# A change to a kernel

A Trainium2 kernel in Tile. Each change is traced through the code before it is run; then its result is given, and at the end why.

## The inputs

From the reference program:

~~~python
D_MODEL = 2048
BATCH = 1
SEQ = 256
DEPTH = 1
CHUNK = 64
EPS = 1e-6
M_WIDTH = D_MODEL // 2
M_HEADS = 4
M_HEAD_DIM = M_WIDTH // M_HEADS
CONV_WIDTH = 4
S_WIDTH = D_MODEL // 4
S_GROUP = 16
S_GROUPS = S_WIDTH // S_GROUP
S_STATE = 64
STEP_MIN = 1e-3
STEP_MAX = 1e-1
N_BRANCH = 2
IN_COLS = 2 * M_WIDTH + S_WIDTH + N_BRANCH * D_MODEL
FFN_HIDDEN = ((-(-8 * D_MODEL // 3) + 255) // 256) * 256
kernel_name = 'hybrid_mlstm_s5_gated_block'
_first_inputs = setup_inputs
_narrow_inputs = setup_inputs
~~~

The reference program's inputs, by name, type and shape:

~~~text
x: float32 [1, 256, 2048]
norm_mix_g: float32 [1, 2048]
w_in: float32 [1, 2048, 6656]
conv_w: float32 [1, 4, 1024]
conv_b: float32 [1, 1024]
w_q: float32 [1, 4, 256, 256]
w_k: float32 [1, 4, 256, 256]
w_v: float32 [1, 4, 256, 256]
w_if: float32 [1, 3072, 8]
b_if: float32 [1, 8]
mh_norm_g: float32 [1, 1024]
skip: float32 [1, 1024]
w_up_m: float32 [1, 1024, 2048]
s5_a_re: float32 [1, 32, 64]
s5_a_im: float32 [1, 32, 64]
s5_log_step: float32 [1, 32]
s5_b_re: float32 [1, 32, 64, 16]
s5_b_im: float32 [1, 32, 64, 16]
s5_c_re: float32 [1, 32, 16, 64]
s5_c_im: float32 [1, 32, 16, 64]
s5_d: float32 [1, 512]
w_glu: float32 [1, 512, 512]
b_glu: float32 [1, 512]
w_up_s: float32 [1, 512, 2048]
b_gate: float32 [1, 4096]
w_out: float32 [1, 2048, 2048]
norm_ffn_g: float32 [1, 2048]
w_ffn_gate: float32 [1, 2048, 5632]
w_ffn_up: float32 [1, 2048, 5632]
w_ffn_down: float32 [1, 5632, 2048]
norm_final_g: float32 [2048]
~~~

## The kernel

This version passes the check below. Parts that the changes do not touch are left out, as marked.

~~~python
import math
from contextlib import ExitStack
import numpy as np
import concourse.bass as bass
import concourse.tile as tile
from concourse import mybir
from concourse._compat import with_exitstack
F32 = mybir.dt.float32
F32R = mybir.dt.float32r
I32 = mybir.dt.int32
AF = mybir.ActivationFunctionType
ALU = mybir.AluOpType
ADD, SUB, MUL, MAX, MIN = ALU.add, ALU.subtract, ALU.mult, ALU.max, ALU.min
P = 128
T = 256
D = 2048
MW = 1024
SW = 512
HID = 5632
EPS = 1e-6
MAGIC = 12582912.0
BIG = -float(2.0**100)
PV = {}
# ... lines 24 to 30 left out
NPV = _o
ORDER = (4, 0, 1, 9, 10, "v", 11, "q", 12, "k", 2, 3, 5, 6, 7, 8)
PACE = [(0,24,1.0),(24,80,0.1),(80,140,0.5)]
PEB = 2.0
L1, L2, EB = (4, 4, 0.5)
NTAIL = 5
SQ = 3
GLU = 3
SLACK = 0.3
@with_exitstack
def block_kernel(ctx: ExitStack, tc: tile.TileContext, d, out):
    nc = tc.nc
    V, A, PE = nc.vector, nc.scalar, nc.tensor
    cp = ctx.enter_context(tc.tile_pool(name="cp", bufs=1))
    wp = ctx.enter_context(tc.tile_pool(name="wp", bufs=4))
    up = ctx.enter_context(tc.tile_pool(name="up", bufs=1))
    tp = ctx.enter_context(tc.tile_pool(name="tp", bufs=6))
    pp = ctx.enter_context(tc.tile_pool(name="pp", bufs=1, space=bass.MemoryType.PSUM))
    NRAW, NHI = (3, 3)
    NU8, NU16, NU32, NT2, NM2 = (10, 2, 1, 3, 4)
    uid = [0]
    def nm(s):
        uid[0] += 1
        return f"{s}_{uid[0]}"
    def u8(shape, dt=F32, name="u"):
        return up.tile(shape, dt, tag="u8", name=nm(name), bufs=NU8)
    def u16(shape, dt=F32, name="U"):
        return up.tile(shape, dt, tag="u16", name=nm(name), bufs=NU16)
    def u32(shape, dt=F32, name="W"):
        return up.tile(shape, dt, tag="u32", name=nm(name), bufs=NU32)
    def t2(shape=(P, 512), dt=F32, name="t"):
        return tp.tile(list(shape), dt, tag="t2k", name=nm(name), bufs=NT2)
    def m2(shape=(P, 512), dt=F32, name="m"):
        return tp.tile(list(shape), dt, tag="m2k", name=nm(name), bufs=NM2)
    def acc_tile():
        return pp.tile([P, 512], F32, tag="acc", name=nm("acc"), bufs=4)
    def aux():
        return pp.tile([P, 512], F32, tag="aux", name=nm("aux"), bufs=4)
    def TS(o, i, s1, s2=None, op0=MUL, op1=None):
        if op1 is None:
            return V.tensor_scalar(o, i, s1, None, op0=op0)
        return V.tensor_scalar(o, i, s1, s2, op0=op0, op1=op1)
    def TT(o, a, b, op):
        return V.tensor_tensor(o, a, b, op=op)
    def STT(o, a, s, b, op0, op1, **kw):
        return V.scalar_tensor_tensor(out=o, in0=a, scalar=s, in1=b, op0=op0, op1=op1, **kw)
    def mm(o, l, r, start, stop):
        return PE.matmul(o, l, r, start=start, stop=stop, skip_group_check=True)
    def f(ap):
        return ap.bitcast(F32)
    pv = cp.tile([P, NPV], F32, name="pv")
    nc.sync.dma_start(pv, d["pv"])
    def pvs(n, i=None, w=1):
        a, b = PV[n]
        if i is None:
            return pv[:, a:b]
        return pv[:, a + i : a + i + w]
    cst = cp.tile([P, 5 * 128 + 2], F32, name="cst")
    ident = cst[:, 0:128]
    upper = cst[:, 128:256]
    lower = cst[:, 256:384]
    ones = cst[:, 384:514]
    maskf = cst[:, 514:642]
    identr = cp.tile([P, 128], F32R, name="identr")
    maskr = cp.tile([P, 128], F32R, name="maskr")
    wif = cp.tile([P, 24, 8], F32, name="wif")
    blocks = []
    def add_mat(name, nchunk, nkp, fn_maker, order=None):
        for n in order if order is not None else range(nchunk):
            for kp in range(nkp):
                blocks.append((d[name][n, kp], fn_maker, (n, kp)))
    raws, splits = {}, {}
    wdma = [None]
    def emit_dma(i):
        if i < len(blocks):
            if i == 3:
                raw = u32([P, 1024], name="raw")
            elif FFN0 + 4 <= i < len(blocks) - NTAIL - 4 and i % 4 == 3:
                raw = u8([P, 1024], name="raw")
            else:
                raw = wp.tile([P, 1024], F32, tag="raw", name=nm("raw"), bufs=NRAW)
            wdma[0] = nc.sync.dma_start(raw, blocks[i][0]).ins
            raws[i] = raw
    def emit_split(i):
        if i < len(blocks):
            raw = raws.pop(i)
            if i >= len(blocks) - NTAIL:
                hl = u8([P, 2, 1024], F32R, name="hl")
                hi, lo = hl[:, 0], hl[:, 1]
            else:
                hi = wp.tile([P, 1024], F32R, tag="hi", name=nm("hi"), bufs=NHI)
                lo = wp.tile([P, 1024], F32R, tag="lo", name=nm("lo"), bufs=NHI)
            A.copy(hi, raw)
            TT(lo, raw, f(hi), SUB)
            splits[i] = (hi, lo)
    def o2_block(acc, lhs, kts, hi, lo, first, last):
        n = len(kts)
        for q, kt in enumerate(kts):
            h = hi[:, q * 512 : (q + 1) * 512]
            l = lo[:, q * 512 : (q + 1) * 512]
            for tt in range(2):
                xh, xl = lhs(kt, tt)
                mm(acc[tt], xh, h, first and q == 0, False)
                mm(acc[tt], xh, l, False, False)
                mm(acc[tt], xl, h, False, last and q == n - 1)
    def lhs_of(hts, lts, per):
        def g(kt, tt):
            a, b = divmod(kt, per)
            s = slice(tt * 128, (tt + 1) * 128)
            return hts[a][:, b, s], lts[a][:, b, s]
        return g
    gens = []
    class Gen:
        def __init__(self, it):
            self.it = it
            self.done = False
            self.ok = 0
            gens.append(self)
        def step(self):
            if self.done:
                return None
            try:
                return next(self.it)
            except StopIteration:
                self.done = True
                return None
        def until(self, key):
            idle = 0
            while key not in state:
                c = self.step()
                idle = 0 if c else idle + 1
                if idle > 4:
                    raise RuntimeError(key)
# ... lines 164 to 197 left out
    def rstd(o, ms, tag):
        w = ms.shape[-1]
        rc = cp.tile([P, w], F32, name=nm("rc"))
        V.reciprocal(rc, ms)
        A.activation(o, rc, AF.Sqrt)
        STT(rc, o, -0.5, ms, MUL, MUL)
        TT(rc, rc, o, MUL)
        STT(o, rc, 1.5, o, ADD, MUL)
    def dve_exp(o, x, w):
        tmp = cp.tile([P, 4, w], F32, name=nm("ex"))
        ib = cp.tile([P, 2, w], I32, name=nm("ei"))
# ... lines 209 to 225 left out
    def s5_gen():
        W = 16
        sm = cp.tile([P, 28, W], F32, name="s5sm")
        sv = lambda i: sm[:, i, :]
        step, er, th, c_, s_, z, q, k, b0, fl, b1, t1, t2_ = (sv(i) for i in range(13))
        ar, ai, fr, fi, am1, inv = (sv(i) for i in range(13, 19))
        sp = u8([P, 2048], name="s5sp")
        pw = sp[:, 0:512].rearrange("p (a b c) -> p a b c", a=2, b=16)
        E = sp[:, 512:1024].rearrange("p (a b c) -> p a b c", a=2, b=16)
        cbd = sp[:, 1024:2048].rearrange("p (a b c) -> p a b c", a=16, b=2)
        nc.gpsimd.memset(cbd, 0.0)
        yield 0.1
        TS(t1, pvs("ls"), -104.0, 88.0, MAX, MIN)
# ... lines 239 to 301 left out
        bx = lambda a: a.unsqueeze(2).broadcast_to([P, 16, 16])
        ta = m2([P, 16, 16])
        tb = m2([P, 16, 16])
        for ri in range(2):
            TT(ta, cc_[:, ri], bx(fr), MUL)
            TT(tb, cc_[:, 1 - ri], bx(fi), MUL)
            for g in range(2):
                ps_ = slice(g * 64, g * 64 + 64)
                o = cbd[ps_, :, ri, g * 16 : g * 16 + 16]
                if ri == 0:
                    TT(o, ta[ps_], tb[ps_], SUB)
                else:
                    STT(o, ta[ps_], -1.0, tb[ps_], MUL, SUB)
            yield 1.6
        state["cbd"] = 1
        while "u" not in state:
            yield 0
        yield 0.01, 0, 1
        uT = s5["ud"]
        bT = s5["bT"]
        bu = u32([P, 2, 16, 256], name="bu")
        for ct in range(4):
            pss = [aux() for _ in range(4)]
            for ri in range(2):
                for jj in range(4):
                    rs = slice(32 * jj, 32 * jj + 32)
                    mm(pss[jj][:, ri * 256 : ri * 256 + 256], bT[rs, ct, ri, :], uT[rs, ct, :], True, True)
            for jj in range(4):
                A.copy(bu[:, :, 4 * ct + jj, :], pss[jj].rearrange("p (r t) -> p r t", r=2))
            yield 0.05, 1.3, 1
        state["bu"] = 1
        V.tensor_copy(pw[:, 0, :, 0], ar)
        V.tensor_copy(pw[:, 1, :, 0], ai)
        n = 1
        while n < 16:
            sr = pw[:, 0, :, 0:n]
            si = pw[:, 1, :, 0:n]
            mr = pw[:, 0, :, n - 1].unsqueeze(2).broadcast_to([P, 16, n])
            mi = pw[:, 1, :, n - 1].unsqueeze(2).broadcast_to([P, 16, n])
            ta = m2([P, 16, n])
            TT(ta, si, mi, MUL)
            TT(pw[:, 0, :, n : 2 * n], sr, mr, MUL)
            TT(pw[:, 0, :, n : 2 * n], pw[:, 0, :, n : 2 * n], ta, SUB)
            TT(ta, si, mr, MUL)
            TT(pw[:, 1, :, n : 2 * n], sr, mi, MUL)
            TT(pw[:, 1, :, n : 2 * n], pw[:, 1, :, n : 2 * n], ta, ADD)
            n *= 2
            yield 0.9
        yield 0.01, 0, L2
        X = bu.rearrange("p r j (q c) -> p r j q c", c=16)
        bc2 = lambda a: a.unsqueeze(1).unsqueeze(3).broadcast_to([P, 2, 16, 16])
        stm = u8([P, 2, 1024], name="stm")
        for tau in range(1, 16):
            pr = X[:, :, :, tau - 1, :]
            cu = X[:, :, :, tau, :]
            ta, tb = (stm[:, k, 0:512].rearrange("p (r j c) -> p r j c", r=2, j=16) for k in range(2))
            TT(ta, pr, bc2(ar), MUL)
            TT(tb, pr, bc2(ai), MUL)
            yield 1.2
            TT(cu, cu, ta, ADD)
            TT(cu[:, 0], cu[:, 0], tb[:, 1], SUB)
            TT(cu[:, 1], cu[:, 1], tb[:, 0], ADD)
            yield 1.3
        state["scan"] = 1
        for ri in range(2):
            V.tensor_copy(E[:, ri], X[:, ri, :, 15, :])
        ta, tb = (stm[:, k, 0:32].rearrange("p (r j) -> p r j", r=2) for k in range(2))
        a16r = pw[:, 0, :, 15].unsqueeze(1).broadcast_to([P, 2, 16])
        a16i = pw[:, 1, :, 15].unsqueeze(1).broadcast_to([P, 2, 16])
        yield 0.8
        for c in range(1, 16):
            TT(ta, E[:, :, :, c - 1], a16r, MUL)
            TT(tb, E[:, :, :, c - 1], a16i, MUL)
            TT(E[:, :, :, c], E[:, :, :, c], ta, ADD)
            TT(E[:, 0, :, c], E[:, 0, :, c], tb[:, 1], SUB)
            TT(E[:, 1, :, c], E[:, 1, :, c], tb[:, 0], ADD)
            if c % 3 == 0:
                yield 1.2
        state["E"] = 1
        ud = s5["ud"]
        def y_mm(jq):
            ps_ = aux()
            for ri in range(2):
                for jj in range(4):
                    j = 4 * jq + jj
                    mm(ps_[32 * jj : 32 * jj + 32, 0:256], cbd[:, j, ri, :], bu[:, ri, j, :], ri == 0, ri == 1)
            STT(ud[:, jq, :], ud[:, jq, :], pvs("s5d", jq), ps_[:, 0:256], MUL, ADD)
        def gelu(h):
            y = ud[:, 2 * h : 2 * h + 2, :]
            t = t2().rearrange("p (a b) -> p a b", a=2)
            A.activation(t, y, AF.Square)
            TS(t, t, 0.044715, 1.0, MUL, ADD)
            TT(t, t, y, MUL)
            A.activation(t, t, AF.Tanh, scale=math.sqrt(2.0 / math.pi))
            STT(t, t, 1.0, y, ADD, MUL)
            A.activation(
                y.rearrange("p a (c q) -> p a c q", q=16),
                t.rearrange("p a (q c) -> p a c q", c=16),
                AF.Copy,
                scale=0.5,
            )
        for jq in range(4):
            js = slice(4 * jq, 4 * jq + 4)
            sh = [P, 4, 16, 15]
            pb = [pw[:, ri, js, :].unsqueeze(3).broadcast_to(sh) for ri in range(2)]
            eb = [E[:, ri, js, 0:15].unsqueeze(2).broadcast_to(sh) for ri in range(2)]
            ta, tb = (stm[:, k, 0:960].rearrange("p (j q c) -> p j q c", j=4, c=15) for k in range(2))
            o = [X[:, ri, js, :, 1:16] for ri in range(2)]
            for ri in range(2):
                TT(ta, pb[0], eb[ri], MUL)
                TT(tb, pb[1], eb[1 - ri], MUL)
                yield 2.1
                TT(o[ri], o[ri], ta, ADD)
                TT(o[ri], o[ri], tb, ADD if ri else SUB)
                yield 2.1
                if jq and not ri:
                    y_mm(jq - 1)
                    yield 0.45, 1.3
            if jq == 2:
                gelu(0)
                yield 1.9
        state["fix"] = 1
        yield 0.01, 0, 1
        y_mm(3)
        yield 0.45, 1.3
        gelu(1)
        yield 1.9, 0, 1
        ygT = ud
        s5["sgt"] = u8([P, 4, 256], name="sgt")
        ghl = u8([P, 2, 4, 256], F32R, name="ghl")
        gh, gl = ghl[:, 0], ghl[:, 1]
        for hh in range(2):
            v2 = lambda a: a[:, 2 * hh : 2 * hh + 2, :].rearrange("p a b -> p (a b)")
            A.copy(v2(gh), v2(ygT))
            TT(v2(gl), v2(ygT), f(v2(gh)), SUB)
            yield 0.7
        s5["yg"] = (ygT, gh, gl)
        state["yg"] = 1
        while "glu" not in state:
            yield 0
        sg = s5["sg"]
        yh, yl = gh, gl
        for hh in range(2):
            fl2 = lambda a: a[:, 2 * hh : 2 * hh + 2, :].rearrange("p a b -> p (a b)")
            TT(fl2(ygT), fl2(ygT), fl2(sg), MUL)
            A.copy(fl2(yh), fl2(ygT))
            TT(fl2(yl), fl2(ygT), f(fl2(yh)), SUB)
        s5["y"] = (yh, yl)
        state["ys"] = 1
        yield 2.2
    ml = {}
    def ml_gen():
        while "xm" not in state:
            yield 0
        yield 0.01, 0, 1
        xm = ml["xm"]
        xmT = u8([P, 8, 256], name="xmT")
        xcT = u8([P, 8, 256], name="xcT")
        ml["xcT"] = xcT
        for c2 in range(4):
            ps_ = aux()
            for cc in range(2):
                for tt in range(2):
                    ct = 2 * c2 + cc
                    c = (cc * 2 + tt) * 128
                    PE.transpose(ps_[:, c : c + 128], xm[:, tt, ct * 128 : ct * 128 + 128], ident)
            A.copy(xmT[:, 2 * c2 : 2 * c2 + 2, :].rearrange("p a b -> p (a b)"), ps_)
            for cc in range(2):
                ct = 2 * c2 + cc
                y = xcT[:, ct, :]
                A.activation(y, xmT[:, ct, :], AF.Identity, scale=pvs("cw", 24 + ct), bias=pvs("cb", ct))
                for k in range(3):
                    s = 3 - k
                    STT(y[:, s:], xmT[:, ct, 0 : 256 - s], pvs("cw", 8 * k + ct), y[:, s:], MUL, ADD)
            yield 2.45, 0.45, 1
        xmh = u8([P, 8, 256], F32R, name="xmh")
        xml = u8([P, 8, 256], F32R, name="xml")
        for hh in range(2):
            sl = slice(4 * hh, 4 * hh + 4)
            fl2 = lambda a: a[:, sl, :].rearrange("p a b -> p (a b)")
            A.copy(fl2(xmh), fl2(xmT))
            TT(fl2(xml), fl2(xmT), f(fl2(xmh)), SUB)
            yield 1.1
        ml["xm2"] = (xmh, xml)
        state["xm2"] = 1
        while "v" not in state:
            yield 0
        yield 0.01, 0, 1
        state["xc"] = 1
        vT = ml["v"]
        vk = u16([P, 2, 2048], name="vk")
        ml["vk"] = vk
        vtok = vk[:, 0].rearrange("p (a b) -> p a b", a=2)
        for st in range(2):
            for e4 in range(2):
                ps_ = aux()
                for e in range(4):
                    PE.transpose(ps_[:, e * 128 : e * 128 + 128], vT[:, e4 * 4 + e, st * 128 : st * 128 + 128], ident)
                A.copy(vtok[:, st, e4 * 512 : e4 * 512 + 512], ps_)
                yield 0.05, 0.45, e4
        gt = cp.tile([P, 2, 8], F32, name="gt")
        def gate_part(i, src, base):
            ps_ = aux()
            for tt in range(2):
                for c in range(8):
                    mm(
                        ps_[:, tt * 8 : tt * 8 + 8],
                        src[:, c, tt * 128 : tt * 128 + 128],
                        wif[:, i * 8 + c, :],
                        c == 0,
                        c == 7,
                    )
                    if c % 4 == 3:
                        yield 0.05, 0.8
            TT(gt, ps_[:, 0:16].rearrange("p (a b) -> p a b", a=2), base, ADD)
        yield from gate_part(2, vT, pvs("bif").unsqueeze(1).broadcast_to([P, 2, 8]))
        del vT
        yield 0.2
        xch = u8([P, 8, 256], F32R, name="xch")
        xcl = u8([P, 8, 256], F32R, name="xcl")
        for hh in range(4):
            sl = slice(2 * hh, 2 * hh + 2)
            fl2 = lambda a: a[:, sl, :].rearrange("p a b -> p (a b)")
            sgt = m2()
            A.activation(sgt, fl2(xcT), AF.Sigmoid)
            TT(fl2(xcT), fl2(xcT), sgt, MUL)
            A.copy(fl2(xch), fl2(xcT))
            TT(fl2(xcl), fl2(xcT), f(fl2(xch)), SUB)
            yield 1.15
        ml["xc2"] = (xch, xcl)
        state["xc2"] = 1
        while "q" not in state:
            yield 0
        yield 0.01, 0, 1
        qT = ml["q"]
        yield from gate_part(0, qT, gt)
        yield 0.2
        while "k" not in state:
            yield 0
        yield 0.01, 0, 1
        kT = ml["k"]
        yield from gate_part(1, kT, gt)
        yield 0.2, 0, L1
        lw = cp.tile([P, 6, 8], F32, name="lw")
        lf, na, ex, rc, w, w2 = (lw[:, i, :] for i in range(6))
        fg = gt[:, :, 4:8]
        v3 = lambda a: a.rearrange("p (a b) -> p a b", a=2)
        TS(v3(na), fg, -1.0)
        TT(v3(na), fg, v3(na), MIN)
        TS(na, na, -87.0, None, MAX)
        dve_exp(ex, na, 8)
        TS(rc, ex, 2.0, None, ADD)
        V.reciprocal(rc, rc)
        TT(w, ex, rc, MUL)
        TT(w2, w, w, MUL)
        TS(rc, w2, 1.0 / 15)
        for c in (1.0 / 13, 1.0 / 11, 1.0 / 9, 1.0 / 7, 0.2, 1.0 / 3):
            STT(rc, rc, c, w2, ADD, MUL)
        STT(rc, rc, 1.0, w, ADD, MUL)
        TS(v3(lf), fg, 0.0, None, MIN)
        state["fence"] = STT(lf, rc, -2.0, lf, MUL, ADD).ins
        yield 2.6
        state["gates"] = 1
        mneg = cp.tile([P, 4, 2], F32, name="mneg")
        enm = cp.tile([P, 4, 2], F32, name="enm")
        den = cp.tile([P, 4, 2], F32, name="den")
        dinv = cp.tile([P, 4, 2], F32, name="dinv")
        ssh = cp.tile([P, 4, 2], F32, name="ssh")
        hc = u8([P, 8, 2, 128], name="hc")
        for hp in range(2):
            hh2 = (2 * hp, 2 * hp + 1)
            hs = slice(2 * hp, 2 * hp + 2)
            Rs, dps, sps = [], [], []
            for h in hh2:
                R = m2([P, 388])
                for kt in range(2):
                    l = lf[:, kt * 4 + h : kt * 4 + h + 1]
                    dg = R[:, 0:128] if kt == 0 else R[:, 260:388]
                    TS(dg, lower, l)
                    STT(dg, ident, gt[:, kt, h : h + 1], dg, MUL, ADD)
                    if kt == 0:
                        TS(R[:, 128:130], ones[:, 0:2], l)
                    else:
                        TS(R[:, 130:260], ones, l)
                Rs.append(R)
                yield 1.0, 0, 0
            yield 0.01, 0, 2
            for h, R in zip(hh2, Rs):
                dp = aux()
                mm(dp[:, 0:130], upper, R[:, 0:130], True, False)
                mm(dp[:, 0:128], identr, maskr, False, False)
                mm(dp[:, 130:388], upper, R[:, 130:388], False, False)
                mm(dp[:, 130:260], ones[:, 0:128], R[:, 0:130], False, False)
                mm(dp[:, 260:388], identr, maskr, False, True)
                for tt in range(2):
                    o, n = (0, 130) if tt == 0 else (130, 258)
                    V.tensor_reduce(mneg[:, h, tt : tt + 1], dp[:, o : o + n], mybir.AxisListType.X, MAX)
                TS(mneg[:, h, :], mneg[:, h, :], -1.0)
                dps.append(dp)
                yield 0.8, 1.1, 0
            wts = []
            for dp, h in zip(dps, hh2):
                wt = m2([P, 390])
                for tt in range(2):
                    o, n = (0, 130) if tt == 0 else (130, 258)
                    A.activation(wt[:, o : o + n], dp[:, o : o + n], AF.Exp, bias=mneg[:, h, tt : tt + 1])
                wts.append(wt)
            A.activation(enm[:, hs, :], mneg[:, hs, :], AF.Exp)
            for h in hh2:
                sp = aux()
                for tt in range(2):
                    o, n = (0, 128) if tt == 0 else (128, 256)
                    for e in range(2):
                        mm(
                            sp[:, o : o + n],
                            qT[:, 2 * h + e, tt * 128 : tt * 128 + 128],
                            kT[:, 2 * h + e, 0:n],
                            e == 0,
                            e == 1,
                        )
                sps.append(sp)
                yield 0.01, 1.3, 0
            pts = []
            for sp, wt, h in zip(sps, wts, hh2):
                pt = m2([P, 3, 128])
                STT(pt[:, 0], sp[:, 0:128], 1.0, wt[:, 0:128], MUL, MUL, accum_out=den[:, h, 0:1])
                STT(
                    pt[:, 1:3],
                    sp[:, 128:384].rearrange("p (a b) -> p a b", a=2),
                    1.0,
                    wt[:, 130:390].rearrange("p (a b) -> p a b", a=2)[:, :, 0:128],
                    MUL,
                    MUL,
                    accum_out=den[:, h, 1:2],
                )
                pts.append(pt)
            dv, iv = den[:, hs, :], dinv[:, hs, :]
            STT(iv, dv, -1.0, dv, MUL, MAX)
            TT(iv, iv, enm[:, hs, :], MAX)
            V.reciprocal(iv, iv)
            yield 1.6, 0, 3
            pTs = []
            for pt in pts:
                tps = aux()
                for b in range(3):
                    PE.transpose(tps[:, b * 128 : b * 128 + 128], pt[:, b, :], ident)
                pT = m2([P, 3, 128])
                A.copy(pT.rearrange("p a b -> p (a b)"), tps[:, 0:384])
                pTs.append(pT)
            yield 0.01, 0.65, 1
            for pT, h in zip(pTs, hh2):
                nps = aux()
                vs = lambda st: vtok[:, st, h * 256 : h * 256 + 256]
                mm(nps[:, 0:256], pT[:, 0], vs(0), True, True)
                mm(nps[:, 256:512], pT[:, 1], vs(0), True, False)
                mm(nps[:, 256:512], pT[:, 2], vs(1), False, True)
                for tt in range(2):
                    o = hc[:, 2 * h : 2 * h + 2, tt, :]
                    nv = nps[:, tt * 256 : tt * 256 + 256].rearrange("p (a b) -> p a b", a=2)
                    A.activation(o, nv, AF.Copy, scale=dinv[:, h, tt : tt + 1])
                    jk = m2([P, 2, 128])
                    A.activation(jk, o, AF.Square, accum_out=ssh[:, h, tt : tt + 1])
                yield 0.01, 1.3, 0
        state["heads"] = 1
        rsh = cp.tile([P, 4, 2], F32, name="rsh")
        fl2 = lambda a: a.rearrange("p a b -> p (a b)")
        TS(fl2(ssh), fl2(ssh), 1.0 / 256, EPS, MUL, ADD)
        rstd(fl2(rsh), fl2(ssh), "h")
        for h in range(4):
            for tt in range(2):
                o = hc[:, 2 * h : 2 * h + 2, tt, :]
                A.activation(o, o, AF.Copy, scale=rsh[:, h, tt : tt + 1])
        yield 0.6, 0, 3
        while "win" not in state:
            yield 0
        so = ml["so"]
        oh = u8([P, 8, 256], F32R, name="oh")
        ol = u8([P, 8, 256], F32R, name="ol")
        for c2 in range(4):
            hps, sps = aux(), aux()
            for src, ps_ in ((hc, hps), (so, sps)):
                for cc in range(2):
                    for tt in range(2):
                        ct = 2 * c2 + cc
                        c = (cc * 2 + tt) * 128
                        PE.transpose(ps_[:, c : c + 128], src[:, ct, tt, :], ident)
            t = m2()
            for cc in range(2):
                ct = 2 * c2 + cc
                ts_ = t[:, cc * 256 : cc * 256 + 256]
                A.activation(ts_, xcT[:, ct, :], AF.Copy, scale=pvs("skip", ct))
                STT(ts_, hps[:, cc * 256 : cc * 256 + 256], pvs("mh", ct), ts_, MUL, ADD)
            TT(t, t, sps, MUL)
            v2 = lambda a: a[:, 2 * c2 : 2 * c2 + 2, :].rearrange("p a b -> p (a b)")
            A.copy(v2(oh), t)
            TT(v2(ol), t, f(v2(oh)), SUB)
            yield 2.1, 0.9, 1
        ml["out"] = (oh, ol)
        state["out"] = 1
        yield 0.1
    hTh = [u8([P, 8, 256], F32R, name="hTh") for _ in range(2)]
    hTl = [u8([P, 8, 256], F32R, name="hTl") for _ in range(2)]
    lhs_h = lhs_of(hTh, hTl, 8)
    r1 = cp.tile([P, 2], F32, name="r1")
    r2 = cp.tile([P, 2], F32, name="r2")
    cur = {}
    s5g, mlg = None, None
    def win_evac(n, acc):
        if n == 4:
            ud = cp.tile([P, 4, 256], F32, name="s5ud")
            s5["ud"] = ud
            rb = s5["r1b"].rearrange("p (q c) -> p q c", c=16).unsqueeze(1).broadcast_to([P, 2, 16, 16])
            for h in range(2):
                o = ud[:, 2 * h : 2 * h + 2, :].rearrange("p a (q c) -> p a q c", c=16)
                TT(o, acc[h].rearrange("p (a c q) -> p a q c", a=2, q=16), rb, MUL)
            state["u"] = 1
        elif n < 2:
            if n == 0:
                ml["xm"] = u8([P, 2, 1024], name="xm")
            for tt in range(2):
                A.activation(
# ... lines 723 to 726 left out
        elif n < 4:
            if n == 2:
                ml["so"] = u8([P, 8, 2, 128], name="so")
            for tt in range(2):
                A.activation(
# ... lines 732 to 738 left out
        else:
            c = n - 5
            key, cc = ("gm", c) if c < 4 else ("gs", c - 4)
            if c == 0:
                mlg.until("heads")
# ... lines 744 to 751 left out
    def gate_ap(key, tt, n):
        return cur[key][:, tt, n * 512 : n * 512 + 512]
    def win_mm(i, nk, hi, lo):
        n, kp = nk
        if kp == 0:
            cur["acc"] = [acc_tile(), acc_tile()]
        if n == 4:
            for q in range(2):
# ... lines 760 to 763 left out
                for ct in range(4):
                    mm(o_(ct), w_(hi, ct), xh, kt == 0 and ct % 2 == 0, False)
                    mm(o_(ct), w_(hi, ct), xl, False, False)
                for ct in range(4):
                    mm(o_(ct), w_(lo, ct), xh, False, kt == 15 and ct % 2 == 1)
        else:
            o2_block(cur["acc"], lhs_h, (2 * kp, 2 * kp + 1), hi, lo, kp == 0, kp == 7)
# ... lines 771 to 778 left out
    def qkv_mm(key):
        def fn(i, nk, hi, lo):
            b = nk[1]
            if b == 0:
# ... lines 783 to 785 left out
                else:
                    cur[key] = u8([P, 8, 256], name=key + "T")
            xh, xl = ml["xm2"] if key == "v" else ml["xc2"]
            for hh in range(2):
                h = 2 * b + hh
                ps_ = aux()
                for et in range(2):
                    for dt in range(2):
                        c = hh * 512 + dt * 256 + et * 128
                        o = ps_[:, et * 256 : et * 256 + 256]
                        wh, wl = hi[:, c : c + 128], lo[:, c : c + 128]
                        mm(o, wh, xh[:, 2 * h + dt, :], dt == 0, False)
                        mm(o, wh, xl[:, 2 * h + dt, :], False, False)
                        mm(o, wl, xh[:, 2 * h + dt, :], False, dt == 1)
                A.activation(
                    cur[key][:, 2 * h : 2 * h + 2, :].rearrange("p a b -> p (a b)"),
# ... lines 802 to 809 left out
    def glu_mm(i, nk, hi, lo):
        b = nk[1]
        if b == 0:
            s5g.until("yg")
            cur["glu"] = [aux(), aux()]
        ygT, gh, gl = s5["yg"]
        for q in range(2):
            kt = 2 * b + q
            for ct in range(4):
                o = cur["glu"][ct // 2][:, (ct % 2) * 256 : (ct % 2) * 256 + 256]
                c = q * 512 + ct * 128
                wh, wl = hi[:, c : c + 128], lo[:, c : c + 128]
                mm(o, wh, gh[:, kt, :], kt == 0 and ct % 2 == 0, False)
                mm(o, wh, gl[:, kt, :], False, False)
                mm(o, wl, gh[:, kt, :], False, kt == 3 and ct % 2 == 1)
        if b == 1:
            sg = s5["sgt"]
# ... lines 827 to 835 left out
    def ups_mm(i, nk, hi, lo):
        n, kp = nk
        if n == 0 and kp == 0:
            s5g.until("ys")
        yh, yl = s5["y"]
        if kp == 0:
            cur["acc"] = [acc_tile(), acc_tile()]
        o2_block(cur["acc"], lhs_of([yh], [yl], 4), (2 * kp, 2 * kp + 1), hi, lo, kp == 0, kp == 1)
        if kp == 1:
            for tt in range(2):
                o = gate_ap("gs", tt, n)
                TT(o, cur["acc"][tt], o, MUL)
    def upm_mm(i, nk, hi, lo):
        n, kp = nk
        if n == 0 and kp == 0:
            mlg.until("out")
            cur["mTh"] = [u8([P, 8, 256], F32R, name="mTh") for _ in range(2)]
            cur["mTl"] = [u8([P, 8, 256], F32R, name="mTl") for _ in range(2)]
        oh, ol = ml["out"]
        if kp == 0:
            cur["acc"] = [acc_tile(), acc_tile()]
        o2_block(cur["acc"], lhs_of([oh], [ol], 8), (2 * kp, 2 * kp + 1), hi, lo, kp == 0, kp == 3)
        if kp == 3:
            for tt in range(2):
                o = gate_ap("gm", tt, n)
                TT(o, cur["acc"][tt], o, MUL)
                TT(o, o, gate_ap("gs", tt, n), ADD)
            later(lambda: merged_T(n))
    def merged_T(n):
        for c2 in range(2):
            ps_ = aux()
            for cc in range(2):
                for tt in range(2):
                    ct = 4 * n + 2 * c2 + cc
                    PE.transpose(
                        ps_[:, (cc * 2 + tt) * 128 : (cc * 2 + tt) * 128 + 128],
                        gate_ap("gm", tt, n)[:, (ct % 4) * 128 : (ct % 4) * 128 + 128],
                        ident,
                    )
            k0 = 4 * n + 2 * c2
            v2 = lambda a: a[k0 // 8][:, k0 % 8 : k0 % 8 + 2, :].rearrange("p a b -> p (a b)")
            A.copy(v2(cur["mTh"]), ps_)
            TT(v2(cur["mTl"]), ps_, f(v2(cur["mTh"])), SUB)
    ss2 = cp.tile([P, 2, 4], F32, name="ss2")
    def out_mm(i, nk, hi, lo):
        n, kp = nk
        if n == 0 and kp == 0:
            cur["x1"] = u16([P, 2, 2048], name="x1")
            nc.sync.dma_start(cur["x1"], d["x"].rearrange("(a p) c -> p a c", p=P))
            cur["h2h"] = [u8([P, 8, 256], F32R, name="h2h") for _ in range(2)]
            cur["h2l"] = [u8([P, 8, 256], F32R, name="h2l") for _ in range(2)]
        if kp == 0:
            cur["acc"] = [acc_tile(), acc_tile()]
# ... lines 889 to 896 left out
    def x1_T(n):
        for c2 in range(2):
            ps_ = aux()
            for cc in range(2):
                ct = 4 * n + 2 * c2 + cc
                for tt in range(2):
                    PE.transpose(
                        ps_[:, (cc * 2 + tt) * 128 : (cc * 2 + tt) * 128 + 128],
                        cur["x1"][:, tt, ct * 128 : ct * 128 + 128],
                        ident,
                    )
            for cc in range(2):
                ct = 4 * n + 2 * c2 + cc
                oh_ = cur["h2h"][ct // 8][:, ct % 8, :]
                ol_ = cur["h2l"][ct // 8][:, ct % 8, :]
                src = ps_[:, cc * 256 : cc * 256 + 256]
                A.activation(oh_, src, AF.Copy, scale=pvs("g2", ct))
                STT(ol_, src, pvs("g2", ct), f(oh_), MUL, SUB)
        if n == 3:
            s = cp.tile([P, 2], F32, name="ssum2")
# ... lines 917 to 920 left out
    def a_tiles(c):
        if c not in aT:
            if c < 6:
                n = 4 if c == 0 else 2
                big = (u32 if c == 0 else u16)([P, n, 2, 4, 256], F32R, name="aT")
                for j in range(n):
                    aT[c + j] = (big[:, j, 0], big[:, j, 1])
            else:
                t = u8([P, 2, 4, 256], F32R, name="aT")
                aT[c] = (t[:, 0], t[:, 1])
        return aT[c]
# ... lines 932 to 951 left out
    def a_T(n, av):
        hh, ll = a_tiles(n)
        for c2 in range(2):
            ps_ = aux()
            for cc in range(2):
                ct = 2 * c2 + cc
                for tt in range(2):
                    PE.transpose(
                        ps_[:, (cc * 2 + tt) * 128 : (cc * 2 + tt) * 128 + 128],
                        av[tt][:, ct * 128 : ct * 128 + 128],
                        ident,
                    )
            v2 = lambda a: a[:, 2 * c2 : 2 * c2 + 2, :].rearrange("p a b -> p (a b)")
            A.copy(v2(hh), ps_)
            TT(v2(ll), ps_, f(v2(hh)), SUB)
    ss3 = cp.tile([P, 2, 4], F32, name="ss3")
    def lhs_a(kt, tt):
        hh, ll = aT[kt // 4]
        s = slice(tt * 128, tt * 128 + 128)
        return hh[:, kt % 4, s], ll[:, kt % 4, s]
    tail = []
    def down_mm(i, nk, hi, lo):
        n, kp = nk
        if n == 3 and kp >= 22 - NTAIL:
            tail.append((hi, lo))
            if kp == 22 - NTAIL:
                A.activation(cp.tile([P, 1], F32, name="pre"), ss3[:, 1, 2:3], AF.Sqrt)
            if kp == 21:
                last = None
                for tt in range(2):
                    with tc.issue_after(last) if tt else ExitStack():
                        for k, (h_, l_) in enumerate(tail):
                            for q in range(2):
                                xh, xl = lhs_a(2 * (22 - NTAIL + k) + q, tt)
                                h, l = (a[:, q * 512 : (q + 1) * 512] for a in (h_, l_))
                                mm(cur["acc"][tt], xh, h, False, False)
                                mm(cur["acc"][tt], xh, l, False, False)
                                last = mm(cur["acc"][tt], xl, h, False, k == NTAIL - 1 and q == 1).ins
                    final(tt, down_evac(n, tt))
            return
        if kp == 0:
            cur["acc"] = [acc_tile(), acc_tile()]
# ... lines 994 to 999 left out
    s012 = cp.tile([P, 2], F32, name="s012")
    def down_evac(n, tt):
        o = cur["x1"][:, tt, n * 512 : n * 512 + 512]
        TT(o, cur["acc"][tt], o, ADD)
        jk = t2()
        A.activation(jk, o, AF.Square, accum_out=ss3[:, tt, n : n + 1])
        y = t2() if n == 3 else o
        TT(y, o, cur["gf"], MUL)
        if n == 2:
            s = s012[:, tt : tt + 1]
            V.tensor_reduce(s, ss3[:, tt, 0:3], mybir.AxisListType.X, ADD)
            TS(s, s, 1.0 / D, EPS, MUL, ADD)
        return y
    def final(tt, y3):
        s3 = cp.tile([P, 1], F32, name=nm("s3"))
        r3 = cp.tile([P, 1], F32, name=nm("r3"))
# ... lines 1016 to 1025 left out
    def win_chunk(n):
        for kp in range(8):
            blocks.append((d["w_in"][n, kp], win_mm, (n, kp)))
    def head_mat(key):
        fn = qkv_mm(key)
        for b in range(2):
            blocks.append((d["w_" + key][b], fn, (0, b)))
# ... lines 1033 to 1051 left out
    def later(fn, delay=1):
        laters.append([delay, fn])
    SL = NHI - 1
    DL = SL + NRAW
    xt = {}
    s1 = cp.tile([P, 2], F32, name="s1")
    def xt_dma(a, n):
        t = (u16 if a >= 8 else u8)([P, n, 256], name="xt")
        nc.sync.dma_start(t.rearrange("p a b -> p (a b)"), d["xT"][:, a * 256 : (a + n) * 256])
        for k in range(n):
            xt[a + k] = t[:, k, :]
    def xt_split(kp):
        for kt in (2 * kp, 2 * kp + 1):
            oh_ = hTh[kt // 8][:, kt % 8, :]
            ol_ = hTl[kt // 8][:, kt % 8, :]
            g = pvs("gmix", kt)
            A.activation(oh_, xt[kt], AF.Copy, scale=g)
            STT(ol_, xt[kt], g, f(oh_), MUL, SUB)
    one2 = cp.tile([P, 2], F32, name="one2")
    nc.gpsimd.memset(one2, 1.0)
    A.copy(cp.tile([P, 2], F32, name="warm"), one2)
    xq = u8([P, 3, 512], name="xq")
    def xt_square(kp):
        a = xt[2 * kp]
        b = xt[2 * kp + 1]
        o = xq[:, 0 if kp == 0 else 1 + kp % 2]
        A.activation(o[:, 0:256], a, AF.Square)
        A.activation(o[:, 256:512], b, AF.Square)
        if kp:
            TT(xq[:, 0], xq[:, 0], o, ADD)
    def rms1():
        ps_ = aux()
        for tt in range(2):
            for h in range(2):
                c = h * 256 + tt * 128
                mm(ps_[:, tt * 2 : tt * 2 + 2], xq[:, 0, c : c + 128], one2, h == 0, h == 1)
        TS(s1, ps_[:, 0:4].rearrange("p (a b) -> p a b", b=2)[:, :, 0], 1.0 / D, EPS, MUL, ADD)
        rstd(r1, s1, "r1")
        dg = m2([P, 256])
        for tt in range(2):
            TS(dg[:, tt * 128 : tt * 128 + 128], ident, r1[:, tt : tt + 1])
        pb = aux()
        mm(pb[:, 0:256], ones[:, 0:128], dg, True, True)
        s5["r1b"] = cp.tile([P, 256], F32, name="r1b")
        A.copy(
            s5["r1b"].rearrange("p (q c) -> p q c", c=16), pb[:, 0:256].rearrange("p (c q) -> p q c", q=16)
        )
# ... lines 1099 to 1106 left out
    for i in range(len(blocks)):
# ... lines 1108 to 1111 left out
        with tc.issue_after(wdma[0]):
            if i == 0:
                xt_dma(12, 4)
            if i == 1:
                s5["cc"] = m2([P, 2, 16, 16], name="s5c")
                nc.sync.dma_start(s5["cc"], d["s5c"])
            if i == 3:
                nc.sync.dma_start(cst, d["cst"])
                A.copy(identr, ident)
                A.copy(maskr, maskf)
            if i == 6:
                nc.sync.dma_start(wif, d["wif"])
                s5["bT"] = u8([P, 4, 2, 128], name="s5bT")
                nc.sync.dma_start(s5["bT"], d["s5bT"])
        if i + SL < 8:
# ... lines 1127 to 1130 left out
        hi, lo = splits.pop(i)
# ... lines 1132 to 1149 left out
def _layout(inputs):
# ... lines 1151 to 1153 left out
    def blk(w, n):
        k, m = w.shape
        return c(w.reshape(k // 256, 2, 128, m // n, n).transpose(3, 0, 2, 1, 4)).reshape(m // n, k // 256, 128, 2 * n)
    def hd(w):
        return c(w.reshape(2, 2, 2, 128, 256).transpose(0, 3, 1, 2, 4)).reshape(2, 128, 1024)
    def col(v):
        return v.reshape(-1, 128).T
# ... lines 1161 to 1183 left out
    a["gf"] = c(np.broadcast_to(g["norm_final_g"], (128, 2048)))
    a["wif"] = c(g["w_if"][0].reshape(24, 128, 8).transpose(1, 0, 2))
    for n in ("w_in", "w_up_s", "w_up_m", "w_out", "w_ffn_gate", "w_ffn_up", "w_ffn_down", "w_glu"):
        a[n] = blk(g[n][0], 512)
# ... lines 1188 to 1203 left out
def kernel(**inputs):
# ... lines 1205 to 1209 left out
    for name, a in lay.items():
        arrays[f"in_{name}_dram"] = a
        d[name] = nc.dram_tensor(f"in_{name}_dram", a.shape, mybir.dt.from_np(a.dtype), kind="ExternalInput").ap()
    out = nc.dram_tensor("out_0_dram", (256, 2048), F32, kind="ExternalOutput").ap()
    with tile.TileContext(nc, schedule_with_timeline_sim=True) as tc:
        block_kernel(tc, d, out)
    r = _run(nc, [arrays], core_ids=[0])
    return np.asarray(r.results[0]["out_0_dram"]).reshape(1, 256, 2048)
~~~

## The check

Each version is built for the chip and then run in the instruction-level simulator with its race detector on. The run must end, and the outputs must be finite and agree with the reference within bounds. A version can fail by a data race, a semaphore race, a deadlock, NaN or inf, wrong values, a read of memory that it has not written, or a refusal by the build. The simulator fills memory that was never written with NaN and refuses most reads of bytes that still belong to an earlier tile. Tile gives a tile its slot at its first write; tiles of one tag take their slots in the order in which the code first writes them, while other ready work may be reordered; a deadlock over slots is found when the kernel is built.

## Change 1, to the kernel above

~~~diff
--- before.py
+++ after.py
@@ -500,20 +500,27 @@
                 A.copy(vtok[:, st, e4 * 512 : e4 * 512 + 512], ps_)
                 yield 0.05, 0.45, e4
         gt = cp.tile([P, 2, 8], F32, name="gt")
+        wifp = u8([P, 24, 32], name="wifp")
+        sel = cp.tile([P, 8], F32, name="sel")
+        nc.gpsimd.memset(wifp, 0.0)
+        nc.gpsimd.tensor_copy(wifp[:, :, 0:8], wif)
+        TT(sel, ident[:, 0:8], ident[:, 32:40], ADD)
+        TT(sel, sel, ident[:, 64:72], ADD)
+        TT(sel, sel, ident[:, 96:104], ADD)
+        yield 0.5
         def gate_part(i, src, base):
             ps_ = aux()
+            for c in range(8):
+                r = 32 * (c % 4)
+                mm(ps_[r : r + 32, 0:256], wifp[:, i * 8 + c, :], src[:, c, :], c < 4, c >= 4)
+            gs = m2([P, 256])
+            A.copy(gs, ps_[:, 0:256])
+            yield 0.05, 1.2, 1
+            pg = aux()
             for tt in range(2):
-                for c in range(8):
-                    mm(
-                        ps_[:, tt * 8 : tt * 8 + 8],
-                        src[:, c, tt * 128 : tt * 128 + 128],
-                        wif[:, i * 8 + c, :],
-                        c == 0,
-                        c == 7,
-                    )
-                    if c % 4 == 3:
-                        yield 0.05, 0.8
-            TT(gt, ps_[:, 0:16].rearrange("p (a b) -> p a b", a=2), base, ADD)
+                mm(pg[:, tt * 8 : tt * 8 + 8], gs[:, tt * 128 : tt * 128 + 128], sel, True, True)
+            TT(gt, pg[:, 0:16].rearrange("p (a b) -> p a b", a=2), base, ADD)
+            yield 0.2, 0.4
         yield from gate_part(2, vT, pvs("bif").unsqueeze(1).broadcast_to([P, 2, 8]))
         del vT
         yield 0.2
~~~

### Trace

1. The diff's places, in order.
 - `wifp = u8([P, 24, 32])`: a new tile of tag u8 (10 slots), 24·32·4 = 3072 B used of a slot.
 - `sel = cp.tile([P, 8])`: 32 B of data in pool cp.
 - Two gpsimd instructions fill `wifp`; three VectorE adds build `sel` from `ident`.
 - `gate_part`, first half: eight matmuls into 32-partition strips of one aux bank, columns 0 to 255, then a ScalarE copy to `gs` (tag m2k, 1 KiB of a 2 KiB slot).
 - `gate_part`, second half: a second aux tile `pg`, two matmuls against `sel`, and the add into `gt`.
 - Removed: the sixteen 8-column matmuls per call, and the yields between them.

2. Who fills `wifp`? `nc.gpsimd.memset(wifp, 0.0)` writes all 24·32 elements, and `tensor_copy(wifp[:, :, 0:8], wif)` overwrites 8 of each 32. Both are SBUF only, so GpSimd may do them. `wif` arrives by the DMA traced at block i == 6. The new code sits after `while "v" not in state`, and the order list puts "v" after five 8-block chunks, at blocks 40 and 41. The producer is therefore traced first, and Tile derives the waits for copy after memset and matmul after copy. No byte is read unwritten.

3. Does `sel` hold what the reduction needs? `ident[:, 0:8]` is 1 at p = j, `ident[:, 32:40]` at p = 32+j, then 64+j and 96+j. After three adds, sel[p, j] = 1 where p mod 32 = j and j < 8. The in-place adds are VectorE dependences that Tile tracks; all operands start at partition 0, so the quadrant hazard does not arise. `ident` is filled by the DMA at i == 3.

4. First half by hand, call i = 2, `src = vT`.
 - c = 0: r = 0, output partitions 0 to 31, weights `wifp[:, 16, :]` (K = 128, M = 32), moving `vT[:, 0, :]` of 256 columns, start True.
 - c = 3: r = 96, start True. c = 4: r = 0 again, start False, stop True. c = 7: r = 96, weights index 23, the last.
 - For i = 0 the indices are 0 to 7, and for i = 1 they are 8 to 15, all inside 24.
 Could the start at c = 1 clear the bits of c = 0? The Trainium skill's PSUM page gives the zero region as the bank times the 32-partition quadrants written. Each of c = 0..3 owns one quadrant, so c = 4..7 find their bits set and add. Different column tiles may share a bank on disjoint partitions, and every matmul uses all 128 rows, so no two row tiles meet. Output size is 256 fp32, half a bank.

5. Is the whole of `ps_[:, 0:256]` written before the ScalarE copy? Four strips of 32 cover 128 partitions, and the zero columns 8 to 31 of each weight block write zeros into partitions r+8 to r+31. No NaN reaches `gs`. Without the memset the strip matmuls would read columns 8 to 31 of each weight block unwritten; the memset covers them.

6. Second half. `gs[:, tt*128 : ...]` is stationary (K = 128, M = 128) and `sel` is moving, so pg[token, tt*8+j] = Σ over p of gs[p, token]·sel[p, j], which is the sum of the four strips' row j. Each strip holds chunks c and c+4, so eight chunks are summed, as the old loop summed them. The second `True, True` clears bits in the bank, but tt = 0 is a completed single matmul and its data stay. All operands are fp32, so only rounding order changes. `TT(gt, pg..., base)` has one PSUM input and writes the [P, 2, 8] shape; with base = gt it is elementwise in place. Values hold.

7. m2k and aux. `gs` is one m2k tile, released by the two matmuls. `ps_` is released by the copy, before `pg` is needed; neither holds a slot while waiting for one behind it. The other users of aux between the yields finish by their own evacuations. Nothing circular appears.

8. Tag u8 is the tight place. `wifp` lives until `gate_part(1, kT)`, so it spans the first writes of xch, xcl and the q tile. Count near k: hTh and hTl (4, needed until the last win chunk), `s5sp` (5), `stm` if the scan is under way (6), xcT (7), wifp (8), xch (9), xcl (10). Then one of q and k, or both, comes from `cur[key] = u8(...)`; the lines choosing the other branch (783 to 785) are left out. The tile `ml["vk"]` has a second half of 8 KiB, which fits one of them. On that count the next tile is an eleventh, against 10 slots.

9. Does the eleventh tile wait for ever? `wifp`, xch and xcl cannot be released until that tile is written and used: xch and xcl feed q and k, and wifp feeds gate k. `s5sp` ends at `y_mm(3)`, which needs an aux slot, and the four `ps_` tiles of that key's two blocks may occupy all four. The hT tiles need win chunks 2 and 3, and the evacuation of chunk 2 needs `so`, a later u8 tile. xcT is read again at the skip term, and that leaves `stm`.

10. What does the release of `stm` need? Its last uses are the jq = 3 products and `TT(o[ri], o[ri], tb, ...)`. They read pw, E and bu and write X; no u8, m2k or aux tile is first written for them. `y_mm(jq - 1)` reads bu at j in the previous group of four, disjoint from the `js` written next, so the fix-up does not wait for it. `gelu(0)` writes `ud` and t2k only. So that VectorE work can run ahead of the blocked evacuation, `stm` can be released, and its slot can serve the eleventh tile. Earlier scan work likewise uses only `bu`, `stm`, `pw`, `E`, `ar` and `ai`; bu is u32, and its matmuls precede.

11. Two limits on step 10. It relies on ready VectorE work being reordered past the stall, which the check text allows. It also depends on `pump` and on uses of `state["fence"]`, both in left-out lines; an edge from that fence to scan work would close a cycle. The printed lines show no such edge. If `stm` had ended by then, or was not yet first written, it drops out of step 8's count.

12. Space. `sel` adds 32 B of data to cp, and `wifp` adds nothing to the pool size, as its slot exists. The total cannot be formed because pv and some cp tiles are unseen.

13. Weighing. Values, PSUM bits, first writes and engine legality close. The riskiest new access is the first write of `wifp` with its long hold on a u8 slot; the printed line that opens a way out is the `stm` fix-up in step 10, which needs no contested slot. Deadlock at build is the one substantial alternative. The forecast is a pass, held with moderate confidence.

Verdict before the run: it passes the check (chance of passing: 57 in 100).

### Result

The version deadlocked.

~~~text
DeadlockException: Deadlock detected!
Tile qT_253_1645 (needed by I-1659, InstActivation from kernel.py::807) is waiting for a slot of tag 'u8' of pool 'up' (bufs=10); all of that tag's slots are held by hTh_1_76, hTh_2_77, hTl_3_78, hTl_4_79, s5sp_25_164, stm_130_928, wifp_230_1532, xcT_146_1016, xch_237_1575, xcl_238_1576.
Tile hi_368_2382 (needed by I-2384, InstTensorCopy from kernel.py::123) is waiting for a slot of tag 'hi' of pool 'wp' (bufs=3); all of that tag's slots are held by hi_285_1850, hi_288_1870, hi_362_2345.
Tile acc_373_2411 (needed by I-2413, InstMatmult from kernel.py::78) is waiting for a slot of tag 'acc' of pool 'pp' (bufs=4); all of that tag's slots are held by acc_304_1966, acc_305_1967, acc_336_2184, acc_337_2185.
Tile raw_367_2380 (needed by I-2381, InstDMACopy from kernel.py::112) is waiting for a slot of tag 'raw' of pool 'wp' (bufs=3); all of that tag's slots are held by raw_350_2277, raw_354_2304, raw_361_2343.
If the tiles on a line above must be live at the same time, raise bufs= for their tag or give some of them another tag.
  line 1221, in kernel: with tile.TileContext(nc, schedule_with_timeline_sim=True) as tc:
~~~

## Trying a fix

The first line names qT_253_1645 as waiting for tag u8, and lists ten holders for ten slots: four hT tiles, s5sp, stm, wifp_230_1532, xcT, xch and xcl. Step 8 reached this same count; step 10 then wrongly trusted that stm would leave. Its release did not come; the cause of that likely lies in left-out lines. Without the line `wifp = u8([P, 24, 32], name="wifp")` the other nine leave a slot for q. With it, wifp is held until `gate_part(1, kT)`, which comes after q. The waits for hi, acc and raw belong to later work, likely stalled behind q. The repair tried here keeps the padded weights out of u8. One call needs only 8·32 fp32, 1 KiB, so an m2k tile per call suffices and adds no pool space.

~~~diff
--- before.py
+++ after.py
@@ -501,8 +501,5 @@
                 yield 0.05, 0.45, e4
         gt = cp.tile([P, 2, 8], F32, name="gt")
-        wifp = u8([P, 24, 32], name="wifp")
         sel = cp.tile([P, 8], F32, name="sel")
-        nc.gpsimd.memset(wifp, 0.0)
-        nc.gpsimd.tensor_copy(wifp[:, :, 0:8], wif)
         TT(sel, ident[:, 0:8], ident[:, 32:40], ADD)
         TT(sel, sel, ident[:, 64:72], ADD)
@@ -510,8 +507,11 @@
         yield 0.5
         def gate_part(i, src, base):
+            wifp = m2([P, 8, 32], name="wifp")
+            nc.gpsimd.memset(wifp, 0.0)
+            nc.gpsimd.tensor_copy(wifp[:, :, 0:8], wif[:, i * 8 : i * 8 + 8, :])
             ps_ = aux()
             for c in range(8):
                 r = 32 * (c % 4)
-                mm(ps_[r : r + 32, 0:256], wifp[:, i * 8 + c, :], src[:, c, :], c < 4, c >= 4)
+                mm(ps_[r : r + 32, 0:256], wifp[:, c, :], src[:, c, :], c < 4, c >= 4)
             gs = m2([P, 256])
             A.copy(gs, ps_[:, 0:256])
~~~

The u8 holders fall to nine, so qT has the tenth slot, as before the change. Each call now holds at most two of four m2k slots, wifp and gs, and both end with matmuls that need no later m2k tile. The stm number 928 precedes xcT's 1016, so the s5 products in m2k were traced earlier. What remains is PSUM faults that the deadlock may have hidden; a pass is likely. Chance of passing: 85 in 100.

The patched version passed the check.

The run confirms that the padded weights fit tag m2k and that the stall over u8 is gone; it does not show why stm stayed, which the try laid, as likely only, to left-out lines, and the version was not run on a chip. The patch cures the fault and keeps the strips. It gives up the single fill: GpSimd now zeroes and copies once per call. One tile in `cp` is another place, its space unknown.

## Why change 1 failed

The rule behind the check is that tiles of one tag share its slots, and a first write that finds every slot held waits until a holder has ended; if none can end before that write, the build stops. Before the change the tag had no spare beyond the q tile while the scan's scratch was held, and the gate weights sat in `wif`, a tile of pool `cp` that took no slot from it.

On a chip. The build stops while the instructions are being ordered, so no program exists and nothing reaches a chip.

The trace in hindsight. Step 10 went wrong with "`stm` can be released, and its slot can serve the eleventh tile". It showed that the fix-up needs no contested slot and took this to mean that the work was free to run. Step 11 then named the kind of edge that would close the cycle, and step 13 still forecast a pass.

Printed code gave a hint of such an edge, though the uses of the handle are left out. `state["fence"] = STT(lf, rc, -2.0, lf, MUL, ADD).ins` keeps an instruction, the kind of handle that `tc.issue_after` takes, and it comes after `gate_part(1, kT, gt)`.

A safer home was in view: step 7 counted `gs` as the one m2k tile of a call, and the weights of one call fit a second. The patched version uses it.

To carry over. When a change adds a long-lived tile to a shared tag, list the holders at each later first write; if they already fill `bufs`, the write can go ahead only when one of them can end without any of its users waiting, through data, a slot or an ordering edge, on that write. Where the lines that order those users are not printed, the release is not shown.
